# A change to a kernel

A Trainium2 kernel in raw Bass. Each change is traced through the code before it is run; then its result is given, and at the end why.

## The inputs

From the reference program:

~~~python
D_MODEL = 1024
BATCH = 1
SEQ = 512
DEPTH = 1
CHUNK = 64
LEFT_CHUNKS = 8
BAND = (LEFT_CHUNKS + 1) * CHUNK
N_HEADS = 8
HEAD_DIM = 64
D_ATTN = N_HEADS * HEAD_DIM
D_CONV = 512
CONV_K = 31
MAX_REL = 128
D_FF = 2816
FFN_CONV_K = 3
EPS = 1e-6
NEG_INF = -1e30
IN_WIDTHS = (D_ATTN, D_ATTN, D_ATTN, D_CONV, D_CONV, D_MODEL, D_MODEL)
D_IN = D_ATTN * 3 + D_CONV * 2 + D_MODEL * 2
N_MEM = 256
R_HEAD = 64
R_HEADS = D_MODEL // R_HEAD
R_WIDTH = R_HEADS * R_HEAD
R_LORA_W = 64
R_LORA_A = 64
R_LORA_G = 160
LNX_EPS = 64e-5
N_HEADS_2 = 16
N_KV = 4
N_HG = N_HEADS_2 // N_KV
CMP_BLOCK = 32
CMP_STRIDE = 16
CMP_HIDDEN = 256
SEL_BLOCK = 64
SEL_TOPK = 16
WINDOW = 512
Q_BLOCK = 32
FORCE_SCORE = 1e4
REL_BUCKETS = 32
REL_MAX_DIST = 128
CA_HEADS = 4
CA_HEAD_DIM = D_MODEL // CA_HEADS
CONV_W = 3
NORM_EPS = 1e-6
QK_EPS = 1e-6
RWKV_COLS = 3 * R_WIDTH + R_LORA_W + R_LORA_A + R_LORA_G
NSA_KV = N_KV * HEAD_DIM
NSA_COLS = N_HEADS_2 * HEAD_DIM + 6 * NSA_KV + 3 * N_HEADS_2
def setup_inputs(seed=0):
    out = dict(first_inputs(seed))
    for name, value in second_inputs(seed + 1).items():
        if name != "x":
            out[name + "_2"] = value
    return out
def setup_inputs(seed=0):
    import zlib
    import numpy as np
    out = dict(_drawn_inputs(seed))
    spreads = {}
    factors = {'b_ada': 2.892,
     'b_in': 7.749,
     'b_dw_conv': 7.42,
     'b_conv_ln': 8.0,
     'b_conv_o': 8.0,
     'b_dw_ffn': 8.0,
     'rel_bias_2': 64.0,
     'norm_mix_2': 4.876,
     'rwkv_w2_2': 23.049,
     'rwkv_a0_2': 4.537,
     'rwkv_kk_2': 64.0,
     'rwkv_ka_2': 8.0,
     'rwkv_lnx_w_2': 64.0,
     'rwkv_lnx_b_2': 64.0,
     'nsa_q_gain_2': 64.0,
     'nsa_k_gain_2': 64.0,
     'cmp_pe_k_2': 64.0,
     'cmp_pe_v_2': 29.672,
     'norm_cross_2': 33.752,
     'norm_mem_2': 39.551,
     'ca_q_gain_2': 38.569,
     'ca_k_gain_2': 43.718,
     'norm_ffn_2': 33.664,
     'ffn_conv_b_2': 47.088,
     'cmp_w1_k_2': 3.88,
     'cmp_w2_k_2': 3.86,
     'cmp_w1_v_2': 3.45,
     'cmp_w2_v_2': 2.901}
    for name, (base, spread) in spreads.items():
        noise = np.random.default_rng([zlib.crc32(name.encode()), seed]).standard_normal(out[name].shape)
        drawn = base * np.exp(spread * noise) if base else spread * noise
        out[name] = __import__('jax').numpy.asarray(drawn.astype(out[name].dtype))
    for name, factor in factors.items():
        out[name] = (out[name] * factor).astype(out[name].dtype)
    return out
~~~

## The kernel

This version passes the check below. Parts that the changes do not touch are left out, as marked.

~~~python
from collections import namedtuple
from contextlib import ExitStack
import numpy as np
import concourse.bass as bass
from concourse import mybir
ALU = mybir.AluOpType
ACT = mybir.ActivationFunctionType
F32 = mybir.dt.float32
F32R = mybir.dt.float32r
AX_X = mybir.AxisListType.X
P = 128
S = 512
D = 1024
DT = D // P
DH = 64
# ... lines 16 to 19 left out
CHUNK = 64
# ... lines 21 to 26 left out
HG = H2 // N_KV
# ... lines 28 to 34 left out
W_SLOTS = 4
# ... lines 36 to 42 left out
ADA_FIRST, ADA_LATE = 16, 32
# ... lines 44 to 48 left out
assert N_RING % W_SLOTS == 0 and N_RING + ADA_LATE == N_UNITS
# ... lines 50 to 52 left out
for _name, _n in STREAM:
    if _name in SPLIT:
        assert U0[_name] % S_SLOTS == 0
# ... lines 56 to 71 left out
CONSTS = [("ident", 128), ("ones", 128), ("blk", 128), ("strict_up", 64), ("incl_up", 64), ("up16", 64),
          ("lo16", 64), ("lo_off", 64), ("eye64", 64), ("scan", 512)]
K0 = {}
N_CONST = 0
for _name, _n in CONSTS:
    K0[_name] = N_CONST
# ... lines 78 to 115 left out
def build_program(nc, stream, cols, const, onehot, c_rows, x_t, mem_t, line1, table2, w2a2, g2, cmp_w2, out, scratch, rows):
    with ExitStack() as ctx:
        def sb(name, shape):
            return ctx.enter_context(nc.sbuf_tensor(name, shape, F32))
        def sem(name):
            return ctx.enter_context(nc.semaphore(name))
        X = sb("X", [P, DT, S])
        h_at = nc.sbuf_base
        H = sb("H", [P, DT, S])
# ... lines 125 to 127 left out
        CON = sb("CON", [P, N_CONST])
        SQ = sb("SQ", [P, 4, S])
        ST = sb("ST", [P, 2, S])
        MOD = sb("MOD", [P, 48])
        GM = sb("GM", [P, 5 * DT])
        OMU = sb("OMU", [P, 28])
        DEC = sb("DEC", [P, DT, S // CHUNK])
        GT = sb("GT", [P, S // P, 3 * H2])
        CW2 = sb("CW2", [P, 2, P + DH])
        TAB = sb("TAB", [BUCKETS, H2])
        SM = sb("SM", [P, 64])
        SEL = sb("SEL", [P, P])
# ... lines 140 to 146 stand in the diff
            width = dict(CONSTS)[name]
            return CON[lo:hi, K0[name]:K0[name] + (n or width)]
        s_prm = sem("params_loaded")
        s_x = sem("x_loaded")
        w_full = [sem(f"w_full{j}") for j in range(W_SLOTS)]
        unit_done = sem("unit_done")
        s_ev = sem("banks_read")
        s_act = sem("act_step")
        s_dve = sem("dve_step")
        s_pe = sem("pe_step")
        s_bar = sem("stage_end")
# ... lines 158 to 211 left out
        e_kk = sem("kk_ready")
        e_sq = sem("kk_squared")
        e_ss = sem("kk_summed")
        e_root = sem("kk_norm_ready")
        e_rp = sem("bonus_terms_ready")
        e_bs = sem("bonus_summed")
        e_done = sem("tile_prepared")
        c_pe = sem("chunk_products")
        c_act = sem("chunk_copies")
        c_dve = sem("chunk_vector_steps")
# ... lines 222 to 227 stand in the diff
        n_hi = sem("nsa_input_high_ready")
        n_lo = sem("nsa_input_low_ready")
        r_mean = sem("rout_mean_ready")
        r_cent = sem("rout_centred")
        r_sqr = sem("rout_squared")
        r_var = sem("rout_squares_summed")
        r_root = sem("rout_deviation_ready")
        r_rec = sem("rout_reciprocal_ready")
        r_bon = sem("rout_bonus_biased")
        r_wide = sem("rout_reciprocal_spread")
# ... lines 238 to 246 left out
        class Steps:
            def __init__(self, s):
                self.s, self.n = s, 0
            def inc(self, ins):
                ins.then_inc(self.s, 1)
                self.n += 1
            def link(self, eng, ins):
                self.inc(ins)
# ... lines 255 to 258 left out
        def pe_unit(pe, stage, n, j, i, per, rhs, bank, ev_wait, lo=0):
# ... lines 260 to 264 left out
            for k, r in enumerate(rhs):
                last = nc.tensor.matmul(bank, W[:, slot, (lo + k) * P:(lo + k + 1) * P], r,
# ... lines 267 to 275 left out
        def act_project(act, stage, dst, n_units, bias=None, func=ACT.Identity, width=S):
            base = BASE[stage]
            u0 = U0[stage]
            with act.Fori(0, n_units // 4) as i:
                for j in range(4):
                    act.wait_ge(unit_done, 4 * i + (u0 + j + 1))
                    b = 0.0 if bias is None else PRM[:, bass.ds(C0[bias[0]] + bias[1] + j + 4 * i, 1)]
                    nc.scalar.activation(dst[:, 4 * i + j, 0:width], psum[j][:, 0:width], func, bias=b)\
                        .then_inc(s_ev, 1)
        def split_weights(pool, stage):
            n = dict(STREAM)[stage]
            u0, p0 = U0[stage], 2 * SPLIT0[stage]
            def one(j, i=None, per=1):
                u = u0 + j
                slot, half = u % W_SLOTS, u % S_SLOTS
                at = 0 if i is None else per * i
                pool.wait_ge(w_full[slot], 16 * (u // W_SLOTS + 1) + (0 if i is None else 16 * (per // W_SLOTS) * i))
                pool.wait_ge(unit_done, at + (u - S_SLOTS + 1))
                nc.gpsimd.tensor_tensor(WH[:, half, :], W[:, slot, :], ZERO[:, 0:1].to_broadcast([P, D]), ALU.add)\
                    .then_inc(s_split, 1)
                pool.wait_ge(s_split, 2 * at + (p0 + 2 * j + 1))
# ... lines 297 to 303 left out
        def pe_split(out_ap, stage, u, w, hi, lo, start, stop):
            w = slice(w * P, (w + 1) * P)
            w_hi, w_lo = WH[:, u % S_SLOTS, w], WL[stage][u % S_SLOTS][:, w]
            nc.tensor.matmul(out_ap, w_hi, hi, start=start, stop=False)
            nc.tensor.matmul(out_ap, w_hi, lo, start=False, stop=False)
            return nc.tensor.matmul(out_ap, w_lo, hi, start=False, stop=stop)
        def pe_unit_split(pe, stage, j, i, per, hi, lo, bank, ev_wait, first=0, ready=None):
# ... lines 311 to 314 left out
            for k in range(len(hi)):
                if ready is not None:
                    ready(k)
                last = pe_split(bank, stage, u, first + k, hi[k], lo[k], start=(k == 0), stop=(k == len(hi) - 1))
            return last
        def pe_project_split(pe, stage, hi, lo, n_units):
            e0 = BASE[stage].ev
            with pe.Fori(0, n_units // 4) as i:
                for j in range(4):
                    pe_unit_split(pe, stage, j, i, 4, hi, lo, psum[j][:, :], 4 * i + (e0 + j - 3)).then_inc(unit_done, 1)
# ... lines 325 to 330 left out
        def dve_norm_lo(dve, stage, hi, lo, shift=None):
            base = BASE[stage]
            for k in range(DT):
                dve.wait_ge(s_act, base.act + DT + 1 + k + 1)
                if shift is None:
                    ins = nc.vector.tensor_tensor(lo[k], H[:, k, :], hi[k], ALU.subtract)
                else:
                    ins = nc.vector.scalar_tensor_tensor(lo[k], H[:, k, :], shift[:, k:k + 1], hi[k], ALU.add,
                                                         ALU.subtract)
                ins.then_inc(s_dve, 1)
        def act_hi(act, hi, src):
            for k, dst in enumerate(hi):
                nc.scalar.activation(dst, src[k], ACT.Copy).then_inc(s_act, 1)
        def dve_lo(dve, first, hi, src, lo):
            for k, dst in enumerate(lo):
                dve.wait_ge(s_act, first + k + 1)
                nc.vector.tensor_tensor(dst, src[k], hi[k], ALU.subtract).then_inc(s_dve, 1)
        def pe_norm(pe, stage, n, width=S):
            base = BASE[stage]
            for k in range(n):
                pe.wait_ge(s_act, base.act + k + 1)
                nc.tensor.matmul(psum[7][:, 0:width], con("ones"), SQ[:, k % 4, 0:width],
# ... lines 353 to 369 left out
        def dve_norm(dve, stage, src, dst, gain, n, shift=None, width=S):
            base = BASE[stage]
            dve_rstd(dve, stage, n, width)
            for k in range(n):
                nc.vector.scalar_tensor_tensor(dst[:, k, 0:width], src[:, k, 0:width], gain[:, k:k + 1],
                                               ST[:, 0, 0:width], ALU.mult, ALU.mult).then_inc(s_dve, 1)
            if shift is not None:
                for k in range(n):
                    dve.wait_ge(s_dve, base.dve + 2 + k + 1)
                    nc.vector.tensor_scalar_add(dst[:, k, 0:width], dst[:, k, 0:width], shift[:, k:k + 1])
# ... lines 380 to 388 left out
        def pe_turn(pe, stage, blocks, split=False):
            base = BASE[stage]
            for b, four in enumerate(blocks):
# ... lines 392 to 395 left out
                for q, src in enumerate(four):
                    last = nc.tensor.transpose(psum[b % 4][:, q * P:(q + 1) * P], src, con("ident"))
                last.then_inc(s_pe, 1)
        def act_turn(act, stage, dsts):
            base = BASE[stage]
            for b, dst in enumerate(dsts):
                act.wait_ge(s_pe, base.pe + b + 1)
                n = dst.shape[-1] if len(dst.shape) == 2 else dst.shape[-1] * dst.shape[-2]
                src = psum[b % 4][:, 0:n]
                if len(dst.shape) == 3:
                    src = src.rearrange("p (a b) -> p a b", b=dst.shape[-1])
                nc.scalar.activation(dst, src, ACT.Copy).then_inc(s_act, 1)
        def dve_turn_lo(dve, stage, hi, lo):
            base = BASE[stage]
            for b, dst in enumerate(lo):
                dve.wait_ge(s_act, base.act + b + 1)
                nc.vector.tensor_tensor(dst, psum[b % 4][:, :], hi[b], ALU.subtract).then_inc(s_dve, 1)
        SCORE_BANK = (0, 1, 6)
        def pe_attend(pe, stage, units):
            a0 = BASE[stage].att
            n = len(units)
            for i in range(n + 3):
                if i < n:
# ... lines 419 to 421 left out
                    for c, (q, k) in enumerate(zip(u["q"], u["k"])):
# ... lines 423 to 425 left out
                if 2 <= i < n + 2:
# ... lines 427 to 431 left out
                    for b in range((u["nk"] + P - 1) // P):
                        w = min(P, u["nk"] - b * P)
                        out_t, in_t = psum[2 + j % 2][0:w, b * P:(b + 1) * P], PB3[:, j % 3, b * P:b * P + w]
                        if w == P:
                            last = nc.tensor.transpose(out_t, in_t, con("ident"))
                        else:
                            last = nc.tensor.matmul(out_t, in_t, con("ident"), start=True, stop=True)
                    last.then_inc(s_tr, 1)
                if i >= 3:
# ... lines 441 to 445 left out
                    for b, v in enumerate(u["v"]):
# ... lines 447 to 450 left out
        def dve_attend(dve, stage, units, steps):
            a0 = BASE[stage].att
            n = len(units)
            for i in range(n + 3):
                if i < n:
# ... lines 456 to 462 left out
                    if u["bias"] is None:
                        ins = nc.vector.tensor_scalar(buf, src, u["scale"], None, ALU.mult)
                    else:
                        ins = nc.vector.scalar_tensor_tensor(buf, src, u["scale"], u["bias"], ALU.mult, ALU.add)
                    ins.then_inc(s_sfree, 1)
# ... lines 468 to 473 left out
                if i >= 3:
# ... lines 475 to 490 left out
                    if u["add"]:
                        dve.wait_ge(s_of, a0 + j)
                        ins = nc.vector.scalar_tensor_tensor(u["out"], src, f, u["out"], ALU.mult, ALU.add)
                    else:
                        ins = nc.vector.tensor_scalar(u["out"], src, f, None, ALU.mult)
                    ins.then_inc(s_of, 1)
        def act_attend(act, stage, units):
            a0 = BASE[stage].att
            n = len(units)
            for i in range(n + 2):
# ... lines 501 to 509 left out
                if i >= 2:
# ... lines 511 to 517 left out
                    nc.scalar.activation(PT3[0:w, j % 2, 0:nb * P], psum[2 + j % 2][0:w, 0:nb * P], ACT.Copy)\
                        .then_inc(s_pt, 1)
        TURN, SUM = 3, 4
        def pe_pairs(pe, stage, units, blocks=None):
            a0, n = BASE[stage].pair, len(units)
            for i in range(n + SUM):
# ... lines 524 to 540 left out
                if i >= SUM:
                    j = i - SUM
                    u = units[j]
                    bank = psum[6 + u["pair"] % 2]
                    if u["first"]:
                        if u["pair"] >= 2:
                            for done in p_out:
                                pe.wait_ge(done, BASE_OUT[stage] + u["pair"] - 1)
# ... lines 549 to 561 left out
        def act_pairs(act, stage, units, out):
            a0, n = BASE[stage].pair, len(units)
            for i in range(n + SUM + 2):
                if TURN <= i < n + TURN:
# ... lines 566 to 570 left out
                    nc.scalar.activation(PT[stage][j % 2][0][:, 0:w], psum[4][:, 0:w], ACT.Copy).then_inc(p_pt[0], 1)
# ... lines 572 to 611 left out
        def pool_pairs(pool, stage, units):
            a0 = BASE[stage].pair
            for i, u in enumerate(units):
                pool.wait_ge(p_rec, a0 + i + 1)
                for c in range(2):
                    m = 16 + 2 * (i % 4) + c
                    p = PB[stage][i % 4][c][:, 0:u["nk"]]
                    if u["gate"] is None:
                        ins = nc.gpsimd.tensor_scalar(p, p, SM[:, m:m + 1], None, ALU.mult)
                    else:
                        ins = nc.gpsimd.tensor_scalar(p, p, SM[:, m:m + 1], u["gate"][c], ALU.mult, ALU.mult)
                    ins.then_inc(p_nrm, 1)
        def act_out1(act, pair):
            nc.scalar.activation(OT1P[0][pair], psum[6 + pair % 2][:, :], ACT.Copy).then_inc(p_out[0], 1)
# ... lines 626 to 629 left out
        def half_out2(pair, c):
            h = 2 * HG * (pair // HG) + HG * c + pair % HG
            lo = DH * (h % 2)
            return OT2[h // 2][lo:lo + DH, :], psum[6 + pair % 2][DH * c:DH * (c + 1), :]
        def act_out2(act, pair):
            nc.scalar.activation(*half_out2(pair, 0), ACT.Copy).then_inc(p_out[0], 1)
        def dve_out2(dve, pair):
            nc.vector.tensor_copy(*half_out2(pair, 1)).then_inc(p_out[1], 1)
        def pe_blocks(pe):
            for qi in range(S // P):
                for c in range(2):
                    for p in range(2):
                        for hg in range(HG):
                            lo = DH * c
                            at = (qi * 8 + HG * p + hg) % 16 * 32
# ... lines 645 to 653 left out
                        last = nc.tensor.transpose(psum[4 + 2 * c + p][:, qi * P:(qi + 1) * P], src, con("ident"))
# ... lines 655 to 737 left out
        def late_modulation(dve, n):
            for j in range(4):
                dve.wait_ge(late_full[j], 16 * (n + 1))
                at = ADA_FIRST + 4 * n + j
                nc.vector.scalar_tensor_tensor(AW[:, j, :], AW[:, j, :], 1.0, CB, ALU.mult, ALU.mult,
                                               accum_out=MOD[:, at:at + 1]).then_inc(s_late, 1)
        def act_mix(act, stage, per, bias_a, bias_b, y, hi):
# ... lines 745 to 749 left out
            def first_part(n):
                act.wait_ge(s_ev, e0 + n + 1)
                nc.scalar.activation(hi[n], y[n], ACT.Copy).then_inc(s_act, 1)
# ... lines 753 to 764 left out
        def dve_mix(dve, stage, per, y, bias, hi, lo):
# ... lines 766 to 771 left out
            def second_part(n):
                dve.wait_ge(s_act, a0 + n + 1)
                nc.vector.tensor_tensor(lo[n], y[n], hi[n], ALU.subtract).then_inc(s_dve, 1)
# ... lines 775 to 803 left out
        def act_up(act, stage, both):
            base = BASE[stage]
            e0, u0, c0, t0, g0 = base.ev, U0[stage], base.conv, base.tap, base.gelu
            w, b = ("w_dw_ffn", "b_dw_ffn") if both else ("ffn_conv", "ffn_conv_b")
            with act.Fori(0, FT // 2) as i:
                for j in range(2):
                    act.wait_ge(s_ev, 4 * i + (e0 + 2 * j - 2))
                    for h in range(2 if both else 1):
# ... lines 812 to 817 left out
                    t = SQ[:, 2 * j + (1 if both else 0), :]
                    nc.scalar.activation(t, t, ACT.Gelu_apprx_tanh if both else ACT.Silu).then_inc(s_gelu, 1)
                    act.wait_ge(s_prod, 2 * i + (base.prod + j + 1))
                    nc.scalar.activation(HIDS[0][:, 2 * i + j, :], SQ[:, 2 * j, :], ACT.Copy).then_inc(s_hi, 1)
        def dve_up(dve, stage, both):
            base = BASE[stage]
            e0, u0, c0, t0, g0, d0 = base.ev, U0[stage], base.conv, base.tap, base.gelu, base.dve
            w = "w_dw_ffn" if both else "ffn_conv"
            nh = 2 if both else 1
            with dve.Fori(0, FT // 2) as i:
                for j in range(2):
                    for h in range(nh):
                        off = FT * h
                        t, bank = SQ[:, 2 * j + h, :], psum[2 * j + h]
                        dve.wait_ge(s_tap, 2 * nh * i + (t0 + nh * j + h + 1))
                        nc.vector.scalar_tensor_tensor(t[:, 1:S], bank[:, 0:S - 1], taps(w, off + j, i, 1),
                                                       t[:, 1:S], ALU.mult, ALU.add).then_inc(s_dve, 1)
                    for h in range(nh):
                        off = FT * h
                        t, bank = SQ[:, 2 * j + h, :], psum[2 * j + h]
                        dve.wait_ge(s_dve, 2 * nh * i + (d0 + nh * j + h + 1))
                        ins = nc.vector.scalar_tensor_tensor(t[:, 2:S], bank[:, 0:S - 2], taps(w, off + j, i, 0),
                                                             t[:, 2:S], ALU.mult, ALU.add)
                    ins.then_inc(s_conv, 1)
                    dve.wait_ge(s_gelu, 2 * i + (g0 + j + 1))
                    if both:
# ... lines 844 to 868 left out
        def act_down(act, stage, dst):
            base = BASE[stage]
            act.wait_ge(unit_done, U0[stage] + FT)
            for n in range(0, DT, 2):
                nc.scalar.activation(dst[:, n, :], psum[n][:, :], ACT.Copy)
        def dve_down(dve, stage, dst):
            base = BASE[stage]
            dve.wait_ge(unit_done, U0[stage] + FT)
            for n in range(1, DT, 2):
                nc.vector.tensor_copy(dst[:, n, :], psum[n][:, :])
# ... lines 879 to 904 left out
        def dve_heads(dve, stage, src, n, group, gain, width, dim):
            base = BASE[stage]
            for t in range(0, n, 4):
# ... lines 908 to 915 left out
                for k in range(4):
                    ins = nc.vector.scalar_tensor_tensor(src[t + k], src[t + k], gain[t + k], SQ[:, k // group, 0:width],
                                                         ALU.mult, ALU.mult)
                    ins.then_inc(s_dve, 1 if k < 3 else 1 + 4 - 4 // group)
# ... lines 920 to 932 left out
        for name, at, stages in (("WL_A", 60, ("mix1", "mixo1", "up1", "down1", "cao", "up2", "down2")),
                                 ("WL_N", 36, ("nsa",)), ("WL_Q", 16, ("caq",))):
            whole = weights(at, name)
            WL.update(dict.fromkeys(stages, [whole[:, half, :] for half in range(S_SLOTS)]))
        halves = [rounded(at, 2, f"WL_C{at}").rearrange("p a b -> p (a b)") for at in (34, 26)]
        WL.update({"mix2": halves, "mixo2": halves})
# ... lines 939 to 941 left out
        def rlist(at, name):
            return [rtiles(a, 1, f"{name}{k}")[0] for k, a in enumerate(at)]
# ... lines 944 to 965 left out
        RT, AT, BT, KT = BIG[:, 0:8, :], BIG[:, 8:16, :], BIG[:, 16:24, :], BIG[:, 24:32, :]
# ... lines 967 to 972 left out
        YR = RT
# ... lines 974 to 1012 left out
        for pair in range(H2 // 2):
            p, hg = pair // HG, pair % HG
            for qi in range(S // P):
                nk = P * (qi + 1)
                for br, (keys, vcol) in enumerate(((KS, 0), (KW, N_KV * DH))):
# ... lines 1018 to 1026 left out
        def blocks2(pair, c):
            p, at = pair // HG, 32 * (pair % HG)
            g = 2 * p + c
            return VCT[at:at + N_CMP, g * DH:(g + 1) * DH], PCT[2 * p + c][at:at + N_CMP, :]
# ... lines 1031 to 1034 left out
                units3.append(dict(
                    q=[Q3[:, 2 * h + c, qi * P:(qi + 1) * P] for c in range(2)],
                    k=[K3[:, 2 * h + c, :] for c in range(2)], nk=N_MEM, bias=None, scale=(D // CA_HEADS) ** -0.5,
                    v=[VT3[:, b, h * 256:(h + 1) * 256] for b in range(2)],
                    out=O3[:, qi, h * 256:(h + 1) * 256], gate=None, add=False, guard=False))
        free = TMP + tiles(51, 2) + h_tiles + [SQ[:, k, :] for k in range(4)] + [ST[:, k, :] for k in range(2)]
        HANDED = [free[9 * p:9 * p + 9] for p in range(2)]
        ND, MD, MO, N2, M2, Rs, U0s, Us, TS = free[18:27]
        N4, M4, M8, F2, U1s, TN = ND, MD, N2, M2, Rs, U0s
        N_CH = S // CHUNK
        def pair3(ap):
# ... lines 1046 to 1064 stand in the diff
                XI, FT2 = HANDED[c % 2][6:8]
# ... lines 1066 to 1073 stand in the diff
                    pe.wait_ge(c_act, 11 * c + cop[n])
                operands = {
                    1: (b, a), 2: (a, b), 3: (k, a), 4: (b, r), 5: (k, r), 6: (b, eye()), 7: (k, eye()), 8: (v, eye()),
                    9: (loc(MD), loc(ND)),
                    10: (loc(ND), loc(MD)),
                    11: (loc(M2), loc(XI)),
                    12: (loc(M2), loc(N2)),
                    13: (loc(N2), loc(M2)),
                    14: (loc(M4), loc(XI)),
                    15: (loc(N4), loc(M4)),
                    16: (loc(M8), loc(XI)),
                    17: (loc(MO), loc(XI)),
# ... lines 1086 to 1179 stand in the diff
        UK = U0["rkv"]
        EH = float(np.exp(-0.5))
        def pe_rprep(pe):
            pe.wait_ge(s_lora, 16)
            def sums(j):
                pe.wait_ge(e_sq, j + 1)
                nc.tensor.matmul(psum[5][:, :], con("blk"), SQ[:, 0, :], start=True, stop=True).then_inc(e_ss, 1)
                pe.wait_ge(e_rp, j + 1)
                nc.tensor.matmul(psum[6][:, :], con("blk"), SQ[:, 1, :], start=True, stop=True).then_inc(e_bs, 1)
            for j in range(DT):
                if j:
# ... lines 1191 to 1201 left out
        def act_rprep(act):
            sw, a, cs, ex, rt = TMP[0], TMP[1], TMP[2], TMP[3], TMP[4]
            for j in range(DT):
# ... lines 1205 to 1209 left out
                for q, dst in enumerate((KT, RT, RV)):
                    act.wait_ge(unit_done, UK + 3 * j + q + 1)
                    nc.scalar.activation(dst[:, j, :], psum[q][:, :], ACT.Copy, scale=OMU[:, 4 + 3 * j + q:5 + 3 * j + q])\
# ... lines 1213 to 1222 left out
        def dve_rprep(dve, steps):
# ... lines 1224 to 1226 left out
            for j in range(DT):
                k, r, v = KT[:, j, :], RT[:, j, :], RV[:, j, :]
                for q, dst in enumerate((k, r, v)):
                    dve.wait_ge(e_keep, 3 * j + q + 1)
                    V.scalar_tensor_tensor(dst[:, 1:S], psum[q][:, 0:S - 1], prm("mu", 4 + 3 * j + q), dst[:, 1:S],
# ... lines 1232 to 1235 left out
                steps.link(dve, V.tensor_tensor_scan(cs, con("scan"), sw, 0.0, ALU.mult, ALU.add))
# ... lines 1237 to 1244 left out
                V.tensor_copy(DEC[:, j, :], inc[:, CHUNK - 1:S:CHUNK])
# ... lines 1246 to 1253 left out
                V.scalar_tensor_tensor(AT[:, j, :], kk, -1.0, ex, ALU.mult, ALU.mult)
# ... lines 1255 to 1260 left out
        SQUARED_AT = {u: n for n, u in enumerate((0, 1, 2, 3, 6, 7, 8, 9, 12, 13, 16, 17))}
        SUMMED_AT, ROOTED_AT, INVERTED_AT = (4, 10, 18), (5, 11, 19), (6, 12)
        SPREAD_AT = {u: n for n, u in enumerate((8, 9, 10, 11, 13, 14, 15, 16))}
        VAR_AT = {u: j for j, u in enumerate((2, 3, 4, 5, 7, 8, 9, 10))}
        OUT_AT = 12
        def spread(bank, q, src):
            return nc.tensor.matmul(bank, SEL[32 * q:32 * q + 32, :], src[32 * q:32 * q + 32, :], start=True, stop=True)
        def pe_nsa(pe):
            base = BASE["nsa"]
            blk = con("blk")
            nc.tensor.matmul(psum[7][:, :], con("ones", lo=DH, hi=DH + 1), RROW, start=True, stop=True).then_inc(n_rstd, 1)
# ... lines 1272 to 1281 left out
            def head_spread(n, bank):
# ... lines 1283 to 1285 left out
                spread(psum[bank][:, :], n % 4, ST[:, n // 4 % 2, :]).then_inc(m_wide, 1)
            for u in range(20):
                pe_unit_split(pe, "nsa", u, 0, 0, *HNP, psum[u % 4][:, :], base.ev + u - 3,
                              ready=(lambda k: pe.wait_ge(n_lo, k + 1)) if u == 0 else None).then_inc(unit_done, 1)
                if u < 8:
                    if u:
                        pe.wait_ge(r_cent, u)
                    nc.tensor.matmul(psum[4][:, :], blk, RT[:, u, :], start=True, stop=True).then_inc(r_mean, 1)
# ... lines 1294 to 1318 left out
        def act_nsa(act):
            base = BASE["nsa"]
            for k in range(DT):
                act.wait_ge(n_h, k + 1)
                nc.scalar.activation(HNP[0][k], H[:, k, :], ACT.Copy).then_inc(n_hi, 1)
# ... lines 1324 to 1329 left out
            for u in range(20):
                act.wait_ge(unit_done, U0["nsa"] + u + 1)
                nc.scalar.activation(NSA[:, u, :], psum[u % 4][:, :], ACT.Copy).then_inc(s_ev, 1)
# ... lines 1333 to 1340 left out
                if 1 <= u <= 8:
# ... lines 1342 to 1344 left out
                    nc.scalar.activation(RSQ[(u - 1) % 2], RT[:, u - 1, :], ACT.Square).then_inc(r_sqr, 1)
# ... lines 1346 to 1351 left out
        def dve_nsa(dve):
# ... lines 1353 to 1367 left out
            def head_norm(n, bank):
# ... lines 1369 to 1371 left out
                V.scalar_tensor_tensor(tile, tile, gain, psum[bank][:, :], ALU.mult, ALU.mult).then_inc(m_app, 1)
            for u in range(20):
                if u < 8:
                    dve.wait_ge(r_mean, u + 1)
                    V.scalar_tensor_tensor(RT[:, u, :], psum[4][:, :], -1.0 / DH, RT[:, u, :], ALU.mult, ALU.add)\
# ... lines 1377 to 1385 left out
                if u >= OUT_AT:
                    j = u - OUT_AT
                    dve.wait_ge(r_wide, 2 * j + 2)
                    V.scalar_tensor_tensor(RT[:, j, :], RT[:, j, :], prm("lnx_w", j), psum[4][:, :], ALU.mult, ALU.mult)\
# ... lines 1390 to 1392 left out
                    V.tensor_tensor(RT[:, j, :], RT[:, j, :], BON[:, j, :], ALU.add).then_inc(r_add, 1)
                    dve.wait_ge(r_add, j + 1)
                    V.tensor_tensor(RT[:, j, :], psum[6][:, :], RT[:, j, :], ALU.mult).then_inc(r_out, 1)
# ... lines 1396 to 1398 left out
        block = ctx.enter_context(nc.Block())
        @block.sync
        def _(sp):
            sp.dma_start(PRM[:], cols[:, :]).then_inc(s_prm, 16)
            sp.dma_start(CON[:], const[:, :]).then_inc(s_prm, 16)
            for j in range(W_SLOTS):
                sp.dma_start(W[:, j, :], stream[j]).then_inc(w_full[j], 16)
            for lo, hi, skip in ((1, ADA_FIRST // W_SLOTS, 0), (ADA_FIRST // W_SLOTS, N_RING // W_SLOTS, ADA_LATE)):
                with sp.Fori(lo, hi) as i:
# ... lines 1408 to 1414 left out
        def _(pool):
# ... lines 1416 to 1427 left out
            pool.tensor_copy(line[:, 0:383], line[:, 383:384].to_broadcast([H1, 383])).then_inc(s_pool, 1)
# ... lines 1429 to 1436 left out
            pool.memset(BIAS1[0:CHUNK, :, S - CHUNK:S], NEG).then_inc(s_pool, 1)
# ... lines 1438 to 1470 left out
        def _(pe):
# ... lines 1472 to 1476 left out
            nc.tensor.matmul(psum[2][:, 0:P], BIG[:, 64, 0:P], con("blk"), start=True, stop=True).then_inc(s_sel, 1)
# ... lines 1478 to 1533 left out
            for kind in range(2):
                blk = (BLK, BLK_V)[kind]
                pe.wait_ge(s_blk, 1 + 2 * kind)
                for q in range(4):
                    slot = (U0["cmp"] + 4 * kind + q) % W_SLOTS
                    pe.wait_ge(w_full[slot], 16 * ((U0["cmp"] + 4 * kind + q) // W_SLOTS + 1))
# ... lines 1540 to 1598 left out
        def _(act):
# ... lines 1600 to 1636 left out
            for k in range(4):
                act.wait_ge(s_act, base.act + 5 + k + 1)
                nc.scalar.activation(CVP[0][k], CV[:, k, :], ACT.Copy).then_inc(s_act, 1)
# ... lines 1640 to 1661 left out
            for j in range(3):
                act.wait_ge(unit_done, U0["rlora"] + j + 1)
                nc.scalar.activation(ZL[:, j, :], psum[j][:, :], ACT.Copy, scale=OMU[:, j:j + 1]).then_inc(s_act, 1)
# ... lines 1665 to 1678 left out
            for g in range(N_KV):
                lo = DH * (g % 2)
# ... lines 1681 to 1683 left out
            for kind, dst in enumerate((HC, HV)):
                act.wait_ge(unit_done, U0["cmp"] + 4 * (kind + 1))
# ... lines 1686 to 1733 left out
        def _(dve):
# ... lines 1735 to 1746 left out
            def modulate(j, i=None):
# ... lines 1748 to 1752 left out
                at = MOD[:, j:j + 1] if i is None else MOD[:, bass.ds(W_SLOTS * i + j, 1)]
# ... lines 1754 to 1844 left out
            for g in range(N_KV):
                lo = DH * (g % 2)
# ... lines 1847 to 1857 left out
            for half in range(2):
                for g in range(N_KV):
                    lo = DH * (g % 2)
# ... lines 1861 to 1939 left out
def kernel(**inputs):
# ... lines 1941 to 1948 left out
    both = np.concatenate([panels(one["w_attn_o"]), panels(one["w_conv_o"])], 2)
# ... lines 1950 to 2006 left out
~~~

## The check

Each version is built for the chip and then run in the instruction-level simulator with its race detector on. The run must end, and the outputs must be finite and agree with the reference within bounds. A version can fail by a data race, a semaphore race, a deadlock, NaN or inf, wrong values, a read of memory that it has not written, or a refusal by the build. The simulator fills memory that was never written with NaN and refuses most reads of bytes that still belong to an earlier tile.

## Change 1, to the kernel above

~~~diff
--- before.py
+++ after.py
@@ -140,7 +140,8 @@
         big_at = nc.sbuf_base
         BIG = sb("BIG", [P, 68, S])
         HR = nc.alloc_sbuf_tensor_at("HR", [P, DT, S], F32R, offset=h_at)
-        psum = [ctx.enter_context(nc.psum_tensor(f"bank{b}", [P, S], F32)) for b in range(8)]
+        BANKS = ctx.enter_context(nc.psum_tensor("banks", [P, 8, S], F32))
+        psum = [BANKS[:, b, :] for b in range(8)]
         def prm(name, j=0, n=1):
             return PRM[:, C0[name] + j:C0[name] + j + n]
         def con(name, n=None, lo=0, hi=P):
@@ -222,6 +223,7 @@
         q_pe = sem("state_products")
         q_act = sem("state_copies")
         q_dve = sem("state_vector_steps")
+        q_both = sem("turning_and_staying_sums")
         s_sel = sem("selector_steps")
         n_rstd = sem("rstd_spread")
         n_h = sem("nsa_input_ready")
@@ -1046,19 +1048,70 @@
             return ap.rearrange("p (j c) -> p j c", c=CHUNK)
         def mask3(name):
             return con(name).rearrange("p (j c) -> p j c", j=1).to_broadcast([P, DT, CHUNK])
+        HALF = DT // 2 * CHUNK
+        def halves(b):
+            return BANKS[:, b:b + 2, 0:HALF]
+        def halves4(b):
+            return halves(b).rearrange("p h (j c) -> p h j c", c=CHUNK)
+        def two_halves(ap):
+            return ap.rearrange("p (h n) -> p h n", h=2)
+        def two_halves4(ap):
+            return ap.rearrange("p (h j c) -> p h j c", h=2, c=CHUNK)
+        def mask4(name):
+            return con(name).rearrange("p (h j c) -> p h j c", h=1, j=1).to_broadcast([P, 2, DT // 2, CHUNK])
+        APART = [1, 6, 2, 7, 3, 8, 4, 5, 9, 10, 11, 12, 13, 14, 15, 16, 17, 18, 19]
+        AT_STEP = {n: k + 1 for k, n in enumerate(APART)}
+        BANK = {n: 2 * (k % 3) for k, n in enumerate(APART[:8])}
+        BANK.update({9: 4, 10: 5, 11: 0, 12: 1, 13: 2, 14: 3, 15: 4, 16: 5, 17: 0, 18: 1, 19: 2})
         def pe_rchunks(pe):
             def full(tile, c):
-                return lambda lo, j: tile[lo:lo + DH, j, c * CHUNK:(c + 1) * CHUNK]
+                return 0, lambda lo, j: tile[lo:lo + DH, j, c * CHUNK:(c + 1) * CHUNK]
             def loc(tile):
-                return lambda lo, j: tile[lo:lo + CHUNK, j * CHUNK:(j + 1) * CHUNK]
+                return 1, lambda lo, j: tile[lo:lo + CHUNK, j * CHUNK:(j + 1) * CHUNK]
             def eye():
-                return lambda lo, j: CON[lo:lo + DH, K0["ident"] + lo:K0["ident"] + lo + DH]
-            def products(done, bank, *pairs):
+                return 0, lambda lo, j: CON[lo:lo + DH, K0["ident"] + lo:K0["ident"] + lo + DH]
+            def half_of(time, lo, j):
+                return CHUNK - lo if time and j >= DT // 2 else lo
+            def product(out_ap, over_time, j, lo, lhs, rhs, start, stop):
+                (time, lhs), (time_r, rhs) = lhs, rhs
+                assert time == time_r
+                at, to = half_of(time, lo, j), half_of(over_time, lo, j)
+                return nc.tensor.matmul(out_ap[to:to + CHUNK, :], lhs(at, j), rhs(at, j), start=start, stop=stop)
+            def products(done, where, over_time, *pairs):
+                for k in range(DT // 2):
+                    for q, (lhs, rhs) in enumerate(pairs):
+                        for j in (k, k + DT // 2):
+                            for lo in (0, CHUNK):
+                                last = product(where(j), over_time, j, lo, lhs, rhs, start=(q == 0),
+                                               stop=(q == len(pairs) - 1))
+                last.then_inc(done, 1)
+            def mixed(done, over_time, turning, staying):
+                where = two_banks(6)
+                both = turning + staying if over_time else staying + turning
+                for k in range(DT // 2):
+                    j = k + DT // 2
+                    apart_from = psum[6][:, j * CHUNK:(j + 1) * CHUNK]
+                    for q, (lhs, rhs) in enumerate(both):
+                        for lo in (0, CHUNK):
+                            product(where(k), over_time, k, lo, lhs, rhs, start=(q == 0), stop=(q == len(both) - 1))
+                        if q < len(turning):
+                            for lo in (0, CHUNK):
+                                product(where(j), over_time, j, lo, *turning[q], start=(q == 0),
+                                        stop=(q == len(turning) - 1))
+                    for q, (lhs, rhs) in enumerate(staying):
+                        for lo in (0, CHUNK):
+                            last = product(apart_from, over_time, j, lo, lhs, rhs, start=(q == 0),
+                                           stop=(q == len(staying) - 1))
+                last.then_inc(done, 1)
+            def one_bank(b):
+                return lambda j: psum[b][:, j * CHUNK:(j + 1) * CHUNK]
+            def two_banks(b):
+                return lambda j: psum[b + 2 * j // DT][:, j % (DT // 2) * CHUNK:(j % (DT // 2) + 1) * CHUNK]
+            def squares(done, b, lhs, rhs):
                 for j in range(DT):
                     for lo in (0, CHUNK):
-                        for q, (lhs, rhs) in enumerate(pairs):
-                            last = nc.tensor.matmul(psum[bank][lo:lo + CHUNK, j * CHUNK:(j + 1) * CHUNK],
-                                                    lhs(lo, j), rhs(lo, j), start=(q == 0), stop=(q == len(pairs) - 1))
+                        last = nc.tensor.matmul(one_bank(b)(j)[lo:lo + CHUNK, :], lhs[1](lo, j), rhs[1](lo, j),
+                                                start=True, stop=True)
                 last.then_inc(done, 1)
             def apart(c, n):
                 r, a, b, k, v = (full(t, c) for t in (RT, AT, BT, KT, RV))
@@ -1066,8 +1119,8 @@
                 if n == 1 and c:
                     pe.wait_ge(c_act, 11 * c)
                     pe.wait_ge(c_dve, 10 * c)
-                vec = {7: 1, 8: 3, 9: 5, 10: 6, 11: 7, 14: 8, 16: 9, 17: 10}
-                cop = {11: 5, 12: 5, 13: 5, 14: 7, 15: 7, 16: 8, 19: 10}
+                vec = {7: 1, 8: 3, 5: 5, 11: 6, 13: 7, 14: 8, 16: 9, 17: 10}
+                cop = {3: 1, 4: 2, 9: 3, 11: 5, 14: 7, 16: 8, 19: 10}
                 if n in vec:
                     pe.wait_ge(c_dve, 10 * c + vec[n])
                 if n in cop:
@@ -1086,94 +1139,116 @@
                     18: (loc(XI), loc(MO)),
                     19: (loc(F2), loc(FT2)),
                 }
-                products(c_pe, (n - 1) % 6, operands[n])
+                if n <= 8:
+                    products(c_pe, two_banks(BANK[n]), True, operands[n])
+                else:
+                    squares(c_pe, BANK[n], *operands[n])
             def along(c, n):
                 AKT, RBT, RKT, Bt, Kt, Vt, XI, FT2, FT4 = HANDED[c % 2]
+                to = two_banks(6)
+                state = 0, loc(TS)[1]
                 if n == 1:
-                    pe.wait_ge(q_dve, 4 * c + 1)
-                    if c:
-                        pe.wait_ge(q_act, 3 * c)
-                    products(q_pe, 6, (full(AT, c), loc(TS)), (loc(AKT), loc(Vt)))
+                    pe.wait_ge(q_dve, 6 * c + 1)
+                    mixed(q_pe, True, [(full(AT, c), state)], [(loc(AKT), loc(Vt))])
                 elif n == 2:
                     pe.wait_ge(q_act, 3 * c + 1)
-                    products(q_pe, 7, (loc(XI), loc(Rs)))
+                    pe.wait_ge(q_dve, 6 * c + 2)
+                    products(q_pe, to, True, (loc(XI), loc(Rs)))
                 elif n == 3:
                     pe.wait_ge(q_act, 3 * c + 2)
                     pe.wait_ge(c_act, 11 * (c + 1))
-                    products(q_pe, 6, (loc(FT4), loc(U0s)))
+                    products(q_pe, to, True, (loc(FT4), loc(U0s)))
                 elif n == 4:
-                    pe.wait_ge(q_dve, 4 * c + 2)
-                    products(q_pe, 7, (loc(FT2), loc(U1s)))
+                    pe.wait_ge(q_dve, 6 * c + 3)
+                    products(q_pe, to, True, (loc(FT2), loc(U1s)))
                 elif n == 5:
-                    pe.wait_ge(q_dve, 4 * c + 3)
-                    products(q_pe, 6, (loc(TS), full(RT, c)), (loc(Us), loc(RBT)), (loc(Vt), loc(RKT)))
+                    pe.wait_ge(q_dve, 6 * c + 4)
+                    mixed(q_pe, False, [(loc(Us), loc(RBT)), (loc(Vt), loc(RKT))], [(state, full(RT, c))])
                 else:
-                    products(q_pe, 7, (loc(Bt), loc(Us)), (loc(Kt), loc(Vt)))
+                    pe.wait_ge(q_act, 3 * c + 3)
+                    pe.wait_ge(q_dve, 6 * c + 5)
+                    products(q_pe, to, False, (loc(Bt), loc(Us)), (loc(Kt), loc(Vt)))
             for c in range(N_CH + 1):
                 for kind, n in ORDER:
                     if kind == "apart" and c < N_CH:
                         apart(c, n)
                     if kind == "along" and c >= 1:
                         along(c - 1, n)
-        ORDER = [("apart", n) for n in range(1, 11)] + [
+        ORDER = [("apart", n) for n in APART[:10]] + [
             ("along", 1), ("apart", 11), ("apart", 12), ("apart", 13), ("along", 2), ("apart", 14), ("apart", 15),
             ("along", 3), ("apart", 16), ("along", 4), ("apart", 17), ("apart", 18), ("along", 5), ("apart", 19),
             ("along", 6)]
         def act_rchunks(act):
             for c in range(N_CH + 1):
                 Bt, Kt, Vt, XI, FT2, FT4 = HANDED[c % 2][3:]
-                copies = {6: (Bt, 5), 7: (Kt, 0), 8: (Vt, 1), 9: (N2, 2), 10: (M2, 3), 12: (N4, 5), 13: (M4, 0),
-                          15: (M8, 2), 17: (FT2, 4), 18: (F2, 5), 19: (FT4, 0)}
+                copies = {6: Bt, 7: Kt, 8: Vt, 9: N2, 10: M2, 12: N4, 13: M4, 15: M8, 17: FT2, 18: F2, 19: FT4}
                 for kind, n in ORDER:
                     if kind == "apart" and c < N_CH and n in copies:
-                        dst, bank = copies[n]
-                        act.wait_ge(c_pe, 19 * c + n)
-                        nc.scalar.activation(dst, psum[bank][:, :], ACT.Copy).then_inc(c_act, 1)
-                    if kind == "along" and c >= 1 and n in (1, 2):
-                        act.wait_ge(q_pe, 6 * (c - 1) + n)
-                        nc.scalar.activation((Rs, U0s)[n - 1], psum[5 + n][:, :], ACT.Copy).then_inc(q_act, 1)
+                        act.wait_ge(c_pe, 19 * c + AT_STEP[n])
+                        if n <= 8:
+                            ins = nc.scalar.activation(two_halves(copies[n]), halves(BANK[n]), ACT.Copy)
+                        else:
+                            ins = nc.scalar.activation(copies[n], psum[BANK[n]][:, :], ACT.Copy)
+                        ins.then_inc(c_act, 1)
+                    if kind == "along" and c >= 1 and n == 1:
+                        act.wait_ge(q_pe, 6 * (c - 1) + 1)
+                        nc.scalar.activation(Rs[:, 0:HALF], psum[6][:, 0:HALF], ACT.Copy).then_inc(q_act, 1)
+                    if kind == "along" and c >= 1 and n == 2:
+                        act.wait_ge(q_pe, 6 * (c - 1) + 2)
+                        nc.scalar.activation(two_halves(U0s), halves(6), ACT.Copy).then_inc(q_act, 1)
                     if kind == "along" and c >= 1 and n == 5:
                         act.wait_ge(q_pe, 6 * (c - 1) + 5)
-                        nc.scalar.activation(RT[:, :, (c - 1) * CHUNK:c * CHUNK], pair3(psum[6][:, :]), ACT.Copy)\
-                            .then_inc(q_act, 1)
+                        nc.scalar.activation(RT[:, 0:DT // 2, (c - 1) * CHUNK:c * CHUNK], pair3(psum[6][:, 0:HALF]),
+                                             ACT.Copy).then_inc(q_act, 1)
         def dve_rchunks(dve):
             nc.vector.memset(TS, 0.0).then_inc(q_dve, 1)
             for c in range(N_CH + 1):
                 AKT, RBT, RKT, Bt, Kt, Vt, XI, FT2, FT4 = HANDED[c % 2]
-                def masked(dst, bank, mask):
-                    nc.vector.tensor_tensor(pair3(dst), pair3(psum[bank][:, :]), mask3(mask), ALU.mult).then_inc(c_dve, 1)
+                def masked(dst, n, mask):
+                    nc.vector.tensor_tensor(two_halves4(dst), halves4(BANK[n]), mask4(mask), ALU.mult).then_inc(c_dve, 1)
                 for kind, n in ORDER:
                     if kind == "apart" and c < N_CH:
                         if n in (1, 2, 3, 4, 5, 11, 14, 16):
-                            dve.wait_ge(c_pe, 19 * c + n)
+                            dve.wait_ge(c_pe, 19 * c + AT_STEP[n])
                         if n == 1:
-                            masked(ND, 0, "up16")
+                            masked(ND, 1, "up16")
                         if n == 2:
-                            masked(MD, 1, "lo16")
-                            masked(MO, 1, "lo_off")
+                            masked(MD, 2, "lo16")
+                            masked(MO, 2, "lo_off")
                             dve.wait_ge(c_dve, 10 * c + 1)
                             nc.vector.tensor_tensor(pair3(XI), pair3(ND), mask3("eye64"), ALU.add).then_inc(c_dve, 1)
                         if n == 3:
-                            masked(AKT, 2, "strict_up")
+                            masked(AKT, 3, "strict_up")
                         if n == 4:
-                            masked(RBT, 3, "incl_up")
+                            masked(RBT, 4, "incl_up")
                         if n == 5:
-                            masked(RKT, 4, "incl_up")
+                            masked(RKT, 5, "incl_up")
                         if n in (11, 14, 16):
                             dve.wait_ge(c_dve, 10 * c + {11: 4, 14: 8, 16: 9}[n])
-                            nc.vector.tensor_tensor(XI, psum[(n - 1) % 6][:, :], XI, ALU.add).then_inc(c_dve, 1)
+                            nc.vector.tensor_tensor(XI, psum[BANK[n]][:, :], XI, ALU.add).then_inc(c_dve, 1)
                     if kind == "along" and c >= 1:
-                        if n in (3, 4, 6):
+                        if n != 2:
                             dve.wait_ge(q_pe, 6 * (c - 1) + n)
+                        if n == 1:
+                            dve.wait_ge(q_dve, 6 * (c - 1) + 1)
+                            nc.vector.tensor_copy(Rs[:, HALF:S], psum[6][:, HALF:S]).then_inc(q_both, 1)
+                            dve.wait_ge(q_both, 2 * (c - 1) + 1)
+                            nc.vector.tensor_tensor(Rs[:, HALF:S], psum[7][:, 0:HALF], Rs[:, HALF:S], ALU.add)\
+                                .then_inc(q_dve, 1)
                         if n == 3:
                             dve.wait_ge(q_act, 3 * (c - 1) + 2)
-                            nc.vector.tensor_tensor(U1s, psum[6][:, :], U0s, ALU.add).then_inc(q_dve, 1)
+                            nc.vector.tensor_tensor(two_halves(U1s), halves(6), two_halves(U0s), ALU.add).then_inc(q_dve, 1)
                         if n == 4:
-                            dve.wait_ge(q_dve, 4 * (c - 1) + 2)
-                            nc.vector.tensor_tensor(Us, psum[7][:, :], U1s, ALU.add).then_inc(q_dve, 1)
+                            dve.wait_ge(q_dve, 6 * (c - 1) + 3)
+                            nc.vector.tensor_tensor(two_halves(Us), halves(6), two_halves(U1s), ALU.add).then_inc(q_dve, 1)
+                        if n == 5:
+                            y = RT[:, DT // 2:DT, (c - 1) * CHUNK:c * CHUNK]
+                            nc.vector.tensor_copy(y, pair3(psum[6][:, HALF:S])).then_inc(q_both, 1)
+                            dve.wait_ge(q_both, 2 * (c - 1) + 2)
+                            nc.vector.tensor_tensor(y, pair3(psum[7][:, 0:HALF]), y, ALU.add).then_inc(q_dve, 1)
                         if n == 6:
-                            nc.vector.tensor_tensor(TN, psum[7][:, :], TS, ALU.add).then_inc(q_dve, 1)
-                            dve.wait_ge(q_dve, 4 * (c - 1) + 4)
+                            nc.vector.tensor_tensor(two_halves(TN), halves(6), two_halves(TS), ALU.add).then_inc(q_dve, 1)
+                            dve.wait_ge(q_dve, 6 * (c - 1) + 6)
                             nc.vector.tensor_tensor(pair3(TS), pair3(TN),
                                                     DEC[:, :, c - 1:c].to_broadcast([P, DT, CHUNK]), ALU.mult)\
                                 .then_inc(q_dve, 1)
~~~

### Trace

1. The hunks, in order.
- PSUM becomes one tensor `BANKS` of shape [P, 8, S], with `psum[b] = BANKS[:, b, :]`.
- A new semaphore `q_both` is added.
- New views with `HALF` = 256, a new step order `APART`, and the tables `AT_STEP` and `BANK`. `mixed` and `squares` are new, `products` is rewritten, and `half_of` swaps the partition halves for tiles j >= 4.
- The `vec` and `cop` wait tables change.
- `along` now uses banks 6 and 7 together, and `q_dve` counts 6 per chunk.
- The ScalarE and VectorE readers follow the new banks.

2. Tables. `BANK`: 1→0, 6→2, 2→4, 7→0, 3→2, 8→4, 4→0, 5→2, each a pair b, b+1. Single banks: 9→4, 10→5, 11→0, 12→1, 13→2, 14→3, 15→4, 16→5, 17→0, 18→1, 19→2.
`c_dve` within a chunk: ND 1, MD 2, MO 3, XI 4, AKT 5, RBT 6, RKT 7, XI adds 8, 9, 10.
`c_act` within a chunk: Bt 1, Kt 2, Vt 3, N2 4, M2 5, N4 6, M4 7, M8 8, FT2 9, F2 10, FT4 11.
The totals 10, 11 and 19 match the constants. `q_dve`: the memset gives 1, then Rs 2, U1s 3, Us 4, y 5, TN 6, TS 7 = 6·1+1, which matches `6 * c + 1`. `q_act`: Rs 1, U0s 2, RT 3.

3. Is any bank overwritten in `apart` before its reader is done?
- Step 7 (banks 0/1, after step 1) waits c_dve 1.
- Step 3 (2/3, after 6) waits c_act 1.
- Step 8 (4/5, after 2) waits c_dve 3.
- Step 4 (0/1, after 7) waits c_act 2.
- Step 5 (2/3, after 3) waits c_dve 5.
- Step 9 (bank 4, after 8) waits c_act 3, which also frees bank 5 for step 10.
- Step 11 (bank 0, after 4) waits c_dve 6, which covers bank 1 for step 12.
- Step 13 (bank 2) waits c_dve 7, and step 14 waits 8.
- Step 15 (bank 4, N2 copy at 4) sits behind c_act 7. Step 16 (bank 5) waits 8.
- Step 17 (bank 0, read by add 8) waits c_dve 10.
- Step 18 (bank 1, N4 copy at 6) is covered by c_act 8. Step 19 (bank 2, M4 copy at 7) waits 10.
- The next chunk waits 11c and 10c.
Every reuse has its wait.

4. Operands of `apart`. ND and MD are ready at c_dve 5 before step 9. XI (4), M2 and N2 (c_act 5) are ready for steps 11 to 13. M4 and N4 need c_act 7, M8 needs 8, and F2 and FT2 need 10; all are waited for.
Aliases: N4 = ND and M4 = MD are written by ScalarE after c_pe 12 and 13, past the readers 9 and 10. VectorE rewrites ND only after c_pe 19(c+1)+1. F2 = M2 is copied after step 18, past the readers 11 to 13.
`HANDED[c % 2]` is rewritten at chunk c+2, after `along(c, 6)` in TensorE order. The Trainium skill, "TensorE: Matmul & The Clock Gate", states that matmuls start and end in program order, so each `c_pe` count covers the earlier matmuls.

5. Layout under `half_of`. Steps 1 to 8 read with time=0 and write with over_time True. For j >= 4, head lo therefore lands on partitions 64−lo. `squares` works in place on each half and keeps that layout. The masks are 128-partition constants that the passing code applied to both halves, which needs the same pattern in each, so a swap leaves them valid.
`along` 1: the state pair reads at lo and writes at 64−lo; AKT/Vt read and write at 64−lo. Rs is swapped, consistent with XI. Steps 2 to 4 stay swapped.
Step 5: Us/RBT read at 64−lo and write at lo; state/RT read and write at lo. Step 6 reads swapped and writes at lo, so TS is unswapped, matching DEC.
`two_banks`: the precedence gives b + (2j // 8), so j=3 goes to bank b, columns 192:256, and j=4 to bank b+1, column 0. This matches `halves(b)` against `two_halves`. The values agree.

6. Accumulation groups. In `products` with two pairs, k goes to bank 6 and j to bank 7, with lo on separate quadrants. q=0 starts and q=1 adds before the next k starts, so one group is open per bank × quadrant.
In `mixed`, where(k) in bank 6 is open over all of `both`, while where(j) is in bank 7. `apart_from` (bank 6, columns 256+64k) starts only after where(k) has closed. The Trainium skill, "PSUM — Partial Sum Buffer", states that a start clears bits and leaves data, so the closed sums stay readable.
Row tiles: in bank b the tile pairs are (0→0, 64→64), and in b+1 they are (0→64, 64→0). Within one loop each bank × quadrant is fed by one row tile, and `apart_from` in bank 6 is also straight. Bank 7 turns straight in steps 2 to 4 and crossed again in step 5, each time behind semaphore waits.

7. Readers after `along` 1. TensorE's `mixed` writes bank 6 columns 0:256 (where(k)), bank 6 columns 256:512 (`apart_from`) and bank 7 columns 0:256, then raises `q_pe` to 6(c−1)+1. Two engines wait on that value.
ScalarE: `act.wait_ge(q_pe, 6 * (c - 1) + 1)`, then `activation(Rs[:, 0:HALF], psum[6][:, 0:HALF], ...)`.
VectorE: `dve.wait_ge(q_pe, 6 * (c - 1) + n)`, `dve.wait_ge(q_dve, 6 * (c - 1) + 1)`, then `tensor_copy(Rs[:, HALF:S], psum[6][:, HALF:S])`.
Does anything order these two reads of bank 6? Take c=1.
- VectorE's last waits before the copy are c_pe 19+8 (step 5), q_pe 1 and q_dve 1 (its own memset). It waits on no `q_act` until n=3, and never on `c_act`.
- Through TensorE, q_pe 1 implies only ScalarE work up to c_act 14, all earlier than the Rs copy.
- ScalarE waits only on c_pe and q_pe, so it sees nothing of VectorE's copy.
Both reads cover all 128 partitions of bank 6. The same page says any two different engines on one bank × quadrant collide, read against read and disjoint columns included, with status 1004 and wrong data. This is an unordered PSUM bank conflict, first met at c=1.

8. The same pattern at `along` 5. ScalarE reads `psum[6][:, 0:HALF]` after q_pe 6(c−1)+5, and VectorE reads `psum[6][:, HALF:S]` after the same count. VectorE's q_act wait at n=3 reaches only 3(c−1)+2, the U0s copy, not the RT copy at 3. This is a second conflict in every chunk. Before the change each of banks 6 and 7 had one reader per step.

9. Remaining waits.
- The removed `pe.wait_ge(q_act, 3 * c)` is replaced by the wait on q_act 3c+3 before step 6.
- Step 2 waits on both Rs writers, and steps 3 to 6 wait on the previous readers of both banks.
- U1s = Rs is written after q_pe 3, past TensorE's read and behind the Rs add at q_dve 2. TN = U0s is written after q_pe 6, behind q_dve 5.
- `q_both` guards each copy-then-add, with the counts 1, 2 at c=1 and 15, 16 at c=8.
- The y write into RT follows q_pe 5, its last reader.
- Each wait names an increment issued earlier in `ORDER`, so no cycle forms.
- Each VectorE instruction has at most one PSUM input, and dim 0 carries the partitions. A step of 512 elements reaches the next bank of the same partition.
- The totals of stage semaphores lie in lines left out and are untouched.

10. Weighing. Counts, layouts and accumulation groups hold, and no operand is shown to be illegal. The fault left is the pair of unordered ScalarE and VectorE reads of bank 6. The lack of order holds on every schedule, first at `along` 1 for c=1 and again at `along` 5. The Trainium skill does not say whether the simulator's detector flags a read against a read in one bank; if it does not, the values would agree. The forecast is a PSUM bank conflict on bank 6.

Verdict before the run: it fails with a data race (chance of passing: 30 in 100).

### Result

The version failed with a data race.

~~~text
PsumBankConflict: PSUM bank conflict (core 0): DVE READ(banks) and the earlier Activation READ(banks) both use PSUM bank 6, partitions 0-31, and nothing orders them: the earlier instruction is Activation instruction #412 and engine DVE is only synchronized with Activation instructions through #409.
Prior Instruction I-11972 : ACT Activation wait:S[state_products]>=1 out=[dt.float32@SQ_set+1024:[[2048, 128], [1, 256]]] in=[dt.float32@banks_set+3072:[[4096, 128], [1, 256]], 0, 1, 0] func=ActivationFunctionType.Copy  update:S[state_copies]++1
Current Instruction I-14487 : DVE TensorCopy wait:S[state_vector_steps]>=1 out=[dt.float32@SQ_set+1280:[[2048, 128], [1, 256]]] in=[dt.float32@banks_set+3328:[[4096, 128], [1, 256]]]  update:S[turning_and_staying_sums]++1
~~~

## Trying a fix

Step 7 found this: Activation #412 is the `Rs[:, 0:HALF]` copy, and DVE's `Rs[:, HALF:S]` copy has only followed Activation through #409. The repair can order each pair of bank 6 reads; `q_act` already counts ScalarE's. The same goes for step 8's pair at `along` 5.

~~~diff
--- before.py
+++ after.py
@@ -1232,4 +1232,5 @@
                         if n == 1:
                             dve.wait_ge(q_dve, 6 * (c - 1) + 1)
+                            dve.wait_ge(q_act, 3 * (c - 1) + 1)
                             nc.vector.tensor_copy(Rs[:, HALF:S], psum[6][:, HALF:S]).then_inc(q_both, 1)
                             dve.wait_ge(q_both, 2 * (c - 1) + 1)
@@ -1243,4 +1244,5 @@
                             nc.vector.tensor_tensor(two_halves(Us), halves(6), two_halves(U1s), ALU.add).then_inc(q_dve, 1)
                         if n == 5:
+                            dve.wait_ge(q_act, 3 * (c - 1) + 3)
                             y = RT[:, DT // 2:DT, (c - 1) * CHUNK:c * CHUNK]
                             nc.vector.tensor_copy(y, pair3(psum[6][:, HALF:S])).then_inc(q_both, 1)
~~~

Counts 3(c-1)+1 and 3(c-1)+3 are the `Rs` and `RT` copies on ScalarE, so both VectorE reads of bank 6 now follow them. ScalarE reaches each copy needing only VectorE steps that stand earlier in `ORDER`, so no cycle forms, and no total changes. Other bank reuses pass through TensorE waits. What remains is a wrong value or a later conflict that this early stop hid, perhaps in a left-out line; that weighs little. Chance of passing: 88 in 100.

The patched version passed the check.

The run confirms that the two `q_act` waits order both pairs of reads, that no deadlock follows and that the values agree; it is no run on a chip. The patch cures the fault and gives up the overlap of the two reads of bank 6 in each pair. The wait at `along` 5 was not tested alone, so its need rests on the code. By the code, letting ScalarE copy all of bank 6 would also serve, provided that each VectorE add then waited on `q_act` for the copied data.

## Why change 1 failed

The rule is on the page "PSUM — Partial Sum Buffer", on which step 7 rests: two engines may not access one bank × quadrant at once, read against read and disjoint columns included. That page measured status 1004 and wrong read data when such accesses overlap, so a chip could meet the same fault whenever these two reads overlap. Before the change each `along` step had one reading engine per bank, which protected these lines.

The trace in hindsight. Step 7 decided it. One figure there can be checked against the message: "ScalarE work up to c_act 14". Before `along(0, 1)` TensorE waits at step 9 of chunk 1 for 11·1+3 = 14, and only the N2 and M2 copies stand between that Vt copy and the copy into `Rs`, so the figure holds. The message settles step 10's doubt: the detector flags read against read. Step 8's second conflict never showed in a message, because the run stopped at the first and the patched version orders both. Step 5 rested on mask contents not printed and step 9 on left-out stage totals; the patched version keeps both as they were, and its values agree in the simulator.

To carry over. When a change splits the evacuation of a PSUM result between ScalarE and VectorE, check by bank × quadrant, not by column range, that the two reads use different banks or different quadrants, or that a chain of waits puts one after the other; a shared wait on the TensorE count orders neither.
